# A change to a kernel

A Trainium2 kernel in raw Bass. Each change is traced through the code before it is run; then its result is given, and at the end why.

## The inputs

From the reference program:

~~~python
D_MODEL = 1024
BATCH = 1
SEQ = 256
DEPTH = 2
CTX_LEN = 256
GRID_W = 64
ROPE_BASE = 10000.0
EPS = 1e-6
Q_BLOCK = 128
MLA_HEADS = 8
MLA_Q_RANK = 256
MLA_KV_RANK = 128
MLA_NOPE = 64
MLA_ROPE = 32
MLA_V = 64
MLA_QK = MLA_NOPE + MLA_ROPE
CONV_CH = 512
CONV_W = 31
GQA_HEADS = 8
GQA_KV_HEADS = 2
GQA_HD = 64
N_BRANCH = 3
IN_SIZES = (MLA_Q_RANK, MLA_KV_RANK, MLA_ROPE, 2 * CONV_CH, GQA_HEADS * GQA_HD, GQA_KV_HEADS * GQA_HD, GQA_KV_HEADS * GQA_HD, N_BRANCH * D_MODEL)
D_IN = MLA_Q_RANK + MLA_KV_RANK + MLA_ROPE + 2 * CONV_CH + GQA_HEADS * GQA_HD + 2 * GQA_KV_HEADS * GQA_HD + N_BRANCH * D_MODEL
N_EXPERTS = 16
N_GROUPS = 4
EXPERTS_PER_GROUP = N_EXPERTS // N_GROUPS
TOP_K = 2
D_EXPERT = 512
kernel_name = "hybrid_mla_conformer_gqa_moe_dit"
_drawn_inputs = setup_inputs
def setup_inputs(seed: int = 0) -> dict:
    key = jax.random.key(seed)
    ks = jax.random.split(key, 32)
    cnt = [0]
    def nrm(shape, scale):
        k = ks[cnt[0]]
        cnt[0] += 1
        return scale * jax.random.normal(k, shape, jnp.float32)
    def gain(shape):
        return 1.0 + nrm(shape, 0.02)
    L, D, E, F = DEPTH, D_MODEL, N_EXPERTS, D_EXPERT
    return {
        'x': nrm((BATCH, SEQ, D), 1.0),
        'c': nrm((BATCH, D), 1.0),
        'ctx': nrm((BATCH, CTX_LEN, D), 1.0),
        'c_ctx': nrm((D,), 1.0),
        'w_mod': nrm((L, D, 6 * D), 0.5 * D ** -0.5),
        'b_mod': nrm((L, 6 * D), 0.02),
        'norm1_g': gain((L, D)),
        'norm2_g': gain((L, D)),
        'w_in': nrm((L, D, D_IN), D ** -0.5),
        'mla_q_norm': gain((L, MLA_Q_RANK)),
        'mla_kv_norm': gain((L, MLA_KV_RANK)),
        'mla_w_uq': nrm((L, MLA_Q_RANK, MLA_HEADS * MLA_QK), MLA_Q_RANK ** -0.5),
        'mla_w_ukv': nrm((L, MLA_KV_RANK, MLA_HEADS * (MLA_NOPE + MLA_V)), MLA_KV_RANK ** -0.5),
        'mla_q_gain': gain((L, MLA_QK)),
        'mla_k_gain': gain((L, MLA_QK)),
        'mla_w_o': nrm((L, MLA_HEADS * MLA_V, D), (MLA_HEADS * MLA_V) ** -0.5),
        'conv_w': nrm((L, CONV_W, CONV_CH), CONV_W ** -0.5),
        'conv_b': nrm((L, CONV_CH), 0.02),
        'conv_ln_g': gain((L, CONV_CH)),
        'conv_ln_b': nrm((L, CONV_CH), 0.02),
        'conv_w_o': nrm((L, CONV_CH, D), CONV_CH ** -0.5),
        'gqa_q_gain': gain((L, GQA_HD)),
        'gqa_k_gain': gain((L, GQA_HD)),
        'gqa_w_o': nrm((L, GQA_HEADS * GQA_HD, D), (GQA_HEADS * GQA_HD) ** -0.5),
        'w_out': nrm((L, D, D), D ** -0.5),
        'router_w': nrm((D, E), D ** -0.5),
        'router_bias': nrm((E,), 0.01),
        'moe_w_gate': nrm((L, E, D, F), D ** -0.5),
        'moe_w_up': nrm((L, E, D, F), D ** -0.5),
        'moe_w_down': nrm((L, E, F, D), F ** -0.5),
    }
def setup_inputs(seed=0):
    import zlib
    import numpy as np
    out = dict(_drawn_inputs(seed))
    spreads = {}
    factors = {'norm1_g': 8.0,
     'mla_q_norm': 8.0,
     'mla_kv_norm': 4.573,
     'mla_q_gain': 8.0,
     'mla_k_gain': 8.0,
     'conv_b': 10.697,
     'conv_ln_g': 3.034,
     'conv_ln_b': 4.478,
     'gqa_q_gain': 8.0,
     'gqa_k_gain': 8.0}
    for name, (base, spread) in spreads.items():
        noise = np.random.default_rng([zlib.crc32(name.encode()), seed]).standard_normal(out[name].shape)
        drawn = base * np.exp(spread * noise) if base else spread * noise
        out[name] = __import__('jax').numpy.asarray(drawn.astype(out[name].dtype))
    for name, factor in factors.items():
        out[name] = (out[name] * factor).astype(out[name].dtype)
    return out
~~~

## The kernel

This version passes the check below. Parts that the changes do not touch are left out, as marked.

~~~python
from contextlib import ExitStack
import concourse.bass as bass
from concourse import mybir
P = 128
D, SEQ, CTX, DEPTH = 1024, 256, 256, 2
LT, CT = SEQ // P, CTX // P
NT = LT + CT
KC = D // P
D_MOD = 6 * D
QR, KVR, ROPE, NOPE, VD, H = 256, 128, 32, 64, 64, 8
QK = NOPE + ROPE
CC, CW = 512, 31
GH, GKV, GD = 8, 2, 64
NE, NG, EG, F = 16, 4, 4, 512
GRID_W = 64
EPS = 1e-6
HALF = 512
COL_CQ, COL_CONV, COL_GQ = 0, QR + KVR + ROPE, QR + KVR + ROPE + 2 * CC
COL_GK = COL_GQ + GH * GD
COL_GATE = COL_GK + 2 * GKV * GD
D_IN = COL_GATE + 3 * D
W_CQKV = QR + KVR + ROPE
ITEMS = 24
LISTW = ITEMS + 2
PADW = SEQ + CW - 1
ZEROED = 16 * 5
HEAD_A = GH + GKV + 1
# ... lines 28 to 30 left out
ALU = mybir.AluOpType
ACT = mybir.ActivationFunctionType
AX = mybir.AxisListType.X
C_ID, C_ROPE = 0, 128
ROPEW = 2 * (2 * 8) + 2 * (2 * 16)
C_ALL = C_ROPE + LT * ROPEW
R_S, R_MASK = 0, 1
R_TRI, R_ONES, R_TOK, R_EID, R_REV, R_GREV, R_IT, R_LT = 0, 128, 256, 260, 276, 292, 296, 304
R_ALL = R_LT + NE * NE
MODB, MODG = D_MOD // HALF, D_MOD // HALF // 4
MODSLOT = (1, 2, 3, 0)
MERGE = (2, 0)
MSLOT = (4, 5, 1, 2, 3, 0)
class Banks:
    def __init__(self, full, free):
        self.full, self.free = full, free
        self.uses = [0] * len(full)
        self.turn = {}
        self.at = {}
    def plan(self, key, banks):
        n = self.turn.get(banks, 0)
        self.turn[banks] = n + 1
        b = banks[n % len(banks)]
        self.at[key] = (b, self.uses[b])
        self.uses[b] += 1
    def wait_free(self, eng, key):
        b, k = self.at[key]
        if k:
            eng.wait_ge(self.free[b], k)
    def wait_full(self, eng, key):
        b, k = self.at[key]
        eng.wait_ge(self.full[b], k + 1)
    def wait_read(self, eng, key):
        b, k = self.at[key]
        eng.wait_ge(self.free[b], k + 1)
    def filled(self, ins, key):
        ins.then_inc(self.full[self.at[key][0]], 1)
    def read(self, ins, key):
        ins.then_inc(self.free[self.at[key][0]], 1)
def backbone(nc, a, consts, out):
    with ExitStack() as ctx:
        sem = lambda n: ctx.enter_context(nc.semaphore(n))
        ps = [ctx.enter_context(nc.psum_tensor(f"bank{i}", [P, HALF], F32)) for i in range(8)]
        base = (nc.sbuf_base + 63) // 64 * 64
        def sb(name, at, shape, dt=F32):
            return nc.alloc_sbuf_tensor_at(name, [P, *shape], dt, offset=base + 4 * at)
# ... lines 77 to 79 left out
        ypad = sb("ypad", o + 2048, [4, 2, PADW])
        cv = sb("cv", o + 2048 + 8 * PADW, [4, 2, SEQ])
        q_tm = sb("q_tm", o, [NT, H, QK])
        kfull = sb("kfull", o + 3072, [NT, H, QK])
        o += 2048 + 8 * PADW + 2048
        v_tm = sb("v_tm", o, [NT, H * VD])
        oT_mla = sb("oT_mla", o, [4, NT * P])
        o += 2048
        x_sb = sb("x_sb", o, [NT, D]); o += 4096
        hT = sb("hT", o, [KC, NT * P]); o += 4096
        rowA = sb("rowA", o, [2, D])
        rowB = sb("rowB", o + 2048, [2, D])
        merged = sb("merged", o, [NT, D]); o += 4096
# ... lines 93 to 110 left out
        rcst = sb("rcst", o - 1536, [R_ALL])
        def small(name, shape):
            nonlocal o
            t = sb(name, o, shape)
            n = 1
            for d in shape:
                n *= d
            o += (n + 7) // 8 * 8
            return t
# ... lines 120 to 123 left out
        convc = small("convc", [4, CW + 3])
# ... lines 125 to 131 left out
        ni = sb("ni", o + 24, [32], I32)
# ... lines 133 to 151 left out
        mods = sb("mods", m0 + 4 * W_CQKV + 1024, [D_MOD])
# ... lines 153 to 163 left out
        mod_d = nc.dram_tensor("mod_d", [2, DEPTH * D_MOD], F32, kind="Internal").ap()
        list_d = [nc.dram_tensor(f"list_d{l}", [P * LISTW, 1], U32, kind="Internal").ap() for l in range(DEPTH)]
        h2_d = [nc.dram_tensor(f"h2_d{l}", [(NT, LT)[l] * P, D], F32, kind="Internal").ap() for l in range(DEPTH)]
        y_d = [nc.dram_tensor(f"y_d{l}", [ITEMS * P, D], F32, kind="Internal").ap() for l in range(DEPTH)]
        ident = cst[:, C_ID:C_ID + P]
        bank = Banks([sem(f"bank_full{i}") for i in range(8)], [sem(f"bank_read{i}") for i in range(8)])
        s_cst, s_c, s_x, s_zero, s_out = sem("s_cst"), sem("s_c"), sem("s_x"), sem("s_zero"), sem("s_out")
        slab_in = [sem(f"slab_in{i}") for i in range(4)]
        mod_in = [sem(f"mod_in{i}") for i in range(4)]
        mod_full, mod_read = sem("mod_full"), sem("mod_read")
        mod_out = [sem(f"mod_out{i}") for i in range(MODG)]
        s_bias = sem("s_bias")
        s_silu_c, s_zset = sem("s_silu_c"), sem("s_zset")
        dve_step, act_step = sem("dve_step"), sem("act_step")
        names = ["pad", "sq", "sqm", "sqrt", "rows1", "rows2", "rows3", "rows4", "par", "h", "csq", "cn", "st", "nrm",
                 "nmax", "cvd", "lnv", "lns", "mg", "xm", "h2", "h2o", "rcst", "mask", "ni", "xf", "scat"]
        S = [{n: sem(f"{n}{l}") for n in names} for l in range(DEPTH)]
        mnames = ["gu", "sig", "h", "xt", "xtA", "xtD", "ht", "htA", "y", "yA", "yD", "cur"]
        M = [{n: sem(f"moe_{n}{l}") for n in mnames} for l in range(DEPTH)]
        m_in = [[sem(f"moe_in{l}_{i}") for i in range(6)] for l in range(DEPTH)]
# ... lines 184 to 186 left out
        QT = [NT, LT]
        keys_of = [(0, NT) if t < LT else (LT, NT) for t in range(NT)]
        def slabs(l):
            T = QT[l] - 1
            def win(c0, w):
                return [(w_cols(a["w_in"][l], c0, w), w)]
            def gates(b):
                for hf in range(2):
                    yield f"g{b}{hf}", win(COL_GATE + b * D + hf * HALF, HALF), (l, "g", b, hf, T)
            def branch(b):
                w = a[("mla_w_o", "conv_w_o", "gqa_w_o")[b]]
                yield f"o{b}", [(w[l].rearrange("(k p) n -> p k n", p=P), None)], (l, "o", b, 1, T)
# ... lines 199 to 211 left out
        def w_cols(w, c0, n):
            return w[:, c0:c0 + n].rearrange("(k p) n -> p k n", p=P)
# ... lines 214 to 221 left out
        def wait_slab(eng, l, name):
            slot, v = slab_at[l, name]
            eng.wait_ge(slab_in[slot], v)
            return slab[slot]
        lo, hi = (0, 1, 2, 3), (4, 5, 6, 7)
        def attn_units(l):
            return [(h, t) for h in range(H) for t in range(QT[l])]
        def plan_layer(l):
            T = QT[l]
# ... lines 231 to 292 left out
            bank.plan((l, "place"), (1,))
            if l + 1 < DEPTH:
                for j in range(MODB):
                    bank.plan((l, "mod", j), (2, 3, 6, 7))
        def par_count(l):
            return 16 * (11 if l == 0 else 10)
        def attn_order(l, kind):
            U = attn_units(l)
            yield 0, "head"
            for i in range(len(U) + 3):
                if i + 1 < len(U) and U[i + 1][1] == 0:
                    yield U[i + 1][0], "head"
                if i < len(U):
                    yield i, "s"
                if 2 <= i <= len(U) + 1:
                    yield i - 2, "pT"
                if i >= 3:
                    yield i - 3, "pv"
        for l in range(DEPTH):
            plan_layer(l)
        def load_expert(sp, l, slot, kind, w):
            src = w.rearrange("o (k p) n -> p (o k) n", p=P)
            dst = slab[slot][:] if kind < 2 else slab[slot][:].rearrange("p (k j) n -> p k (j n)", k=4)
            sp.dma_start(dst, src).then_inc(m_in[l][slot], 16)
        def store_item(sp, l, m, u, item):
            sp.wait_ge(m["yA"], item + 2)
            sp.wait_ge(m["yD"], item + 2)
            sp.dma_start(y_d[l][bass.ds(item * P, P), :], yg[:, u, :]).then_inc(m_yo[l][u], 16)
        block = ctx.enter_context(nc.Block())
        @block.sync
        def _(sp):
# ... lines 324 to 327 left out
            with sp.Fori(0, MODG) as i:
                for u in range(4):
                    sp.wait_ge(mod_read, 4 * i + (u + 1))
                    sp.dma_start(slab[u][:], w_v[:, :, bass.ds((4 * i + u) * HALF, HALF)]).then_inc(mod_in[u], 16)
            for l in range(DEPTH):
                mine = [q for q in slab_plan if q[0] == l]
                for n, (_, name, src, slot, loads, last) in enumerate(mine):
                    if n >= 4:
                        bank.wait_full(sp, mine[n - 4][5])
                    elif l and n == 1:
                        for t in range(NT):
                            sp.wait_ge(m_yk[t], 32 * l)
                    elif l == 0:
                        sp.wait_ge(mod_read, MODB + 1 + slot)
                    if name == "up":
                        flat = slab[slot][:].rearrange("p k n -> p (k n)")
                        uq = a["mla_w_uq"][l].rearrange("(k p) n -> p k n", p=P)
# ... lines 345 to 354 left out
                def load_item(u, e):
                    for kind, w in enumerate(("moe_w_gate", "moe_w_up", "moe_w_down")):
                        yield kind, MSLOT[3 * u + kind], a[w][l][e]
                slot_last = {1: mine[13][5], 2: mine[14][5], 3: mine[15][5], 0: mine[16][5], 4: mine[12][5], 5: mine[12][5]}
                for u in range(2):
                    for kind, slot, w in load_item(u, slice(u, u + 1)):
                        bank.wait_full(sp, slot_last[slot])
                        load_expert(sp, l, slot, kind, w)
                        if (u, kind) == (0, 1) and l + 1 < DEPTH:
                            w_v = a["w_mod"][l + 1].rearrange("(k p) n -> p k n", p=P)
                            for j in range(MODB):
# ... lines 366 to 368 left out
                                slot_last[at] = (l, "mod", j)
                sp.wait_ge(S[l]["ni"], 1)
                pairs = sp.value_load(ni[0:1, ITEMS:ITEMS + 1], min_val=NE // 2, max_val=ITEMS // 2)
                with sp.Fori(1, pairs) as q:
# ... lines 373 to 384 left out
        def _(pe):
            def fill(key, mms):
                bank.wait_free(pe, key)
                ins = None
                for ins in mms:
                    pass
                bank.filled(ins, key)
            def pb(key):
                return ps[bank.at[key][0]]
            pe.wait_ge(s_cst, 16)
            pe.wait_ge(s_c, 32)
            pe.transpose(ps[7][:, 0:2 * KC], crow[0:2 * KC, :], ident[0:2 * KC, 0:2 * KC]).then_inc(mod_full, 1)
            pe.wait_ge(s_silu_c, 2)
            with pe.Fori(0, MODG) as i:
                for u in range(4):
                    pe.wait_ge(mod_in[u], 16 * i + 16)
                    pe.wait_ge(mod_read, 4 * i + (u + 1))
                    for k in range(KC):
                        mm = pe.matmul(ps[u][0:2, :], sT[:, k:2 * KC:KC], slab[u][:, k, :], start=k == 0, stop=k == KC - 1)
                    mm.then_inc(mod_full, 1)
            def transposes(key, parts, rows=P):
                bank.wait_free(pe, key)
                for src, c in parts:
                    k, n = src.shape[0], src.shape[-1]
                    mm = pe.transpose(pb(key)[0:n, c:c + k], src, ident[0:k, 0:k])
                bank.filled(mm, key)
            def product(key, lhs, rhs, n, c=0, rows=P):
                bank.wait_free(pe, key)
                for k in range(len(lhs)):
                    mm = pe.matmul(pb(key)[0:rows, c:c + n], lhs[k], rhs[k], start=k == 0, stop=k == len(lhs) - 1)
                bank.filled(mm, key)
            for l in range(DEPTH):
                T, s = QT[l], S[l]
                def h_transposes(t):
                    pe.wait_ge(s["h"], t + 1)
                    for hf in range(2):
                        transposes((l, "h", t, hf), [(htile[:, t % 2, (4 * hf + c) * P:(4 * hf + c + 1) * P], c * P) for c in range(4)])
                def project(name, t, w, key=None):
                    sl = wait_slab(pe, l, name)
                    product(key or (l, name, t), [hT[:, k, t * P:(t + 1) * P] for k in range(KC)], [sl[:, k, 0:w] for k in range(KC)], w)
                for t in range(T):
                    h_transposes(t)
                    bank.wait_read(pe, (l, "h", t, 0))
                    bank.wait_read(pe, (l, "h", t, 1))
                    project("b1", t, CC)
                for t in range(T):
                    project("b2", t, CC)
                for t in range(T, NT):
                    h_transposes(t)
# ... lines 434 to 452 left out
                for c in range(3):
                    tiles = range(T) if c < 2 else range(NT)
                    transposes((l, "cT", c), [(cqkv[:, t, c * P:(c + 1) * P], t * P) for t in tiles])
                pe.wait_ge(s["cvd"], 4)
                for t in range(T):
                    r = (t % LT) * P
# ... lines 459 to 477 left out
                def branch(b, hf, t):
                    oT = (oT_mla, zT, oT_gqa)[b]
                    wo = wait_slab(pe, l, f"o{b}")[:].rearrange("p (k j) n -> p k (j n)", k=4)
                    product((l, "o", b, hf, t), [oT[:, c, t * P:(t + 1) * P] for c in range(4)],
                            [wo[:, c, hf * HALF:(hf + 1) * HALF] for c in range(4)], HALF)
# ... lines 483 to 487 left out
                U = attn_units(l)
# ... lines 489 to 535 left out
                def h2_transposes(t):
                    pe.wait_ge(s["h2"], t + 1)
                    for hf in range(2):
                        transposes((l, "h2", t, hf), [(htile[:, t % 2, (4 * hf + c) * P:(4 * hf + c + 1) * P], c * P) for c in range(4)])
# ... lines 540 to 546 left out
                def modulation(js):
                    for j in js if l + 1 < DEPTH else ():
                        at = MODSLOT[j % 4]
                        pe.wait_ge(mod_in[at], 16 * (MODG + j // 4 + 1))
                        product((l, "mod", j), [sT[:, k:2 * KC:KC] for k in range(KC)], [slab[at][:, k, :] for k in range(KC)], HALF, rows=2)
# ... lines 552 to 580 left out
                def gather_T(item, u):
                    pe.wait_ge(m_xg[l][u], item)
                    for hf, X in enumerate((X0, X1)):
                        for c in range(4):
                            mm = pe.transpose(X[:, c * P:(c + 1) * P], xg[:, u, (4 * hf + c) * P:(4 * hf + c + 1) * P], ident)
                        mm.then_inc(m["xt"], 1)
# ... lines 587 to 623 left out
        def _(act):
            steps = [0]
            def step(ins):
                ins.then_inc(act_step, 1)
                steps[0] += 1
                act.wait_ge(act_step, steps[0])
            def copy_of(key, dst, src):
                bank.wait_full(act, key)
                bank.read(act.activation(dst, src, ACT.Copy), key)
            def pb(key):
                return ps[bank.at[key][0]]
            act.wait_ge(mod_full, 1)
            act.activation(csig[:], ps[7][:, 0:2 * KC], ACT.Sigmoid).then_inc(s_silu_c, 1)
            act.wait_ge(mod_full, 4)
            act.dma_start(x_sb[:, 0:LT, :], a["x"].rearrange("o (t p) d -> p (o t) d", p=P)).then_inc(s_x, 16)
            act.dma_start(x_sb[:, LT:NT, :], a["ctx"].rearrange("o (t p) d -> p (o t) d", p=P)).then_inc(s_x, 16)
            def modulation_out(l, g):
                w = D_MOD // MODG
                act.dma_start(mod_d[:, l * D_MOD + g * w:l * D_MOD + (g + 1) * w], mods[0:2, g * w:(g + 1) * w]).then_inc(mod_out[g], 16)
            for l in range(DEPTH):
                T, s, m = QT[l], S[l], M[l]
                def square(n, t):
                    if n:
                        act.wait_ge(s["sq"], n)
                    act.activation(junk[:], x_sb[:, t, :], ACT.Square, accum_out=ssum[:, 0, t:t + 1]).then_inc(s["sq"], 1)
                def root(n, t):
                    act.wait_ge(s["sqm"], n + 1)
                    act.activation(ssum[:, 2, t:t + 1], ssum[:, 1, t:t + 1], ACT.Sqrt).then_inc(s["sqrt"], 1)
                def h_copies(name, t):
                    for hf in range(2):
                        key = (l, name, t, hf)
                        copy_of(key, hT[:, 4 * hf:4 * hf + 4, t * P:(t + 1) * P], pb(key)[:].rearrange("p (c n) -> p c n", c=4))
                def conv_input_gates():
                    for t in range(T):
                        key = (l, "b2", t)
                        bank.wait_full(act, key)
                        if t >= 2:
                            bank.wait_read(act, (l, "b1", t - 2))
                        bank.read(act.activation(sgt[:, t % 2, :], pb(key)[:], ACT.Sigmoid), key)
                if l == 0:
                    act.wait_ge(s_x, 32)
                    for t in range(NT):
                        square(t, t)
                    for g in range(MODG):
                        act.wait_ge(mod_read, 4 * (g + 1) + 4)
                        modulation_out(l, g)
                    for t in range(NT):
                        root(t, t)
                    for t in range(T):
                        h_copies("h", t)
                    conv_input_gates()
                    for g in range(MODG):
                        act.wait_ge(mod_out[g], 16)
                else:
# ... lines 678 to 708 left out
                def conv_gate(hf):
                    for t in range(T):
                        key = (l, "g", 1, hf, t)
                        bank.wait_full(act, key)
                        bank.read(act.activation(merged[:, t, hf * HALF:(hf + 1) * HALF], pb(key)[:], ACT.Sigmoid), key)
# ... lines 714 to 741 left out
                act.activation(stat[:, :, HEAD_A:35], stat[:, :, HEAD_A:35], ACT.Sqrt).then_inc(s["st"], 1)
                U = attn_units(l)
                for kind in ("gqa", "mla"):
                    d = QK if kind == "mla" else GD
                    kslot = (lambda h: h % 2) if kind == "mla" else (lambda h: h // 4)
                    scale = float(d) ** -0.5
                    for i, stage in attn_order(l, kind):
                        key = (l, kind, stage, i)
                        if stage == "head":
                            if kind == "mla" or i % 4 == 0:
                                key = (l, kind, "kT", i)
                                copy_of(key, headT[0:d, kslot(i), 1, :], pb(key)[0:d, :])
                            continue
                        h, t = U[i]
                        n = keys_of[t][1] - keys_of[t][0]
                        if stage == "s":
                            act.wait_ge(s["nmax"], (len(U) if kind == "mla" else 0) + i + 1)
                            bank.wait_full(act, key)
                            if i >= 2:
# ... lines 761 to 787 left out
                def h2_store(t):
                    if t not in stored:
                        stored.append(t)
                        act.wait_ge(s["h2"], t + 1)
                        act.dma_start(h2_d[l][t * P:(t + 1) * P, :], htile[:, t % 2, :]).then_inc(s["h2o"], 16)
# ... lines 793 to 822 left out
                with act.Fori(0, pairs) as q:
                    for u in range(2):
                        done = 2 * q + (u + 1)
                        act.wait_ge(m["gu"], 4 * q + (2 * u + 1))
                        act.wait_ge(m["h"], done)
                        act.activation(sg[:, u, :], ps[2][:], ACT.Silu).then_inc(m["sig"], 1)
                        act.wait_ge(m["xt"], 4 * q + (2 * u + 3))
                        act.activation(xgT[:, 1 - u, 0:4, :], X0[:].rearrange("p (c n) -> p c n", c=4), ACT.Copy).then_inc(m["xtA"], 1)
# ... lines 831 to 840 left out
        def _(dve):
            steps = [0]
            def step(ins):
                ins.then_inc(dve_step, 1)
                steps[0] += 1
                dve.wait_ge(dve_step, steps[0])
            def pb(key):
                return ps[bank.at[key][0]]
            TT, TS, STT, RED = dve.tensor_tensor, dve.tensor_scalar, dve.scalar_tensor_tensor, dve.tensor_reduce
            dve.sem_inc(mod_read, 4)
            dve.memset(zero[:], 0).then_inc(s_zset, 1)
            dve.wait_ge(s_silu_c, 1)
            TT(sT[:], ps[7][:, 0:2 * KC], csig[:], ALU.mult).then_inc(s_silu_c, 1)
            def mean(l, n, t):
                dve.wait_ge(S[l]["sq"], n + 1)
                TS(ssum[:, 1, t:t + 1], ssum[:, 0, t:t + 1], 1.0 / D, EPS, ALU.mult, ALU.add).then_inc(S[l]["sqm"], 1)
            dve.wait_ge(s_bias, 16)
            with dve.Fori(0, MODG) as i:
                for u in range(4):
                    dve.wait_ge(mod_full, 4 * i + (u + 2))
                    cols = mods[0:2, bass.ds((4 * i + u) * HALF, HALF)]
                    TT(cols, ps[u][0:2, :], cols, ALU.add).then_inc(mod_read, 1)
            for l in range(DEPTH):
                T, s, m = QT[l], S[l], M[l]
                def scales(k, rows, n_rows, n):
                    dve.wait_ge(S[k][rows], n_rows)
                    for r in range(n):
                        ins = STT(out=rowA[:, r, :], in0=rowA[:, r, :], scalar=1.0, in1=normg[:], op0=ALU.add, op1=ALU.mult)
                    step(ins)
                def normalise(k, n, t, free, done):
                    dve.wait_ge(S[k]["sqrt"], n + 1)
                    step(dve.reciprocal(ssum[:, 2, t:t + 1], ssum[:, 2, t:t + 1]))
                    free(k, t)
                    step(STT(out=htile[:, t % 2, :], in0=x_sb[:, t, :], scalar=ssum[:, 2, t:t + 1], in1=rowA[:, t // LT, :],
                             op0=ALU.mult, op1=ALU.mult))
                    TT(htile[:, t % 2, :], htile[:, t % 2, :], rowB[:, t // LT, :], ALU.add).then_inc(S[k][done], 1)
                def free1(k, t):
                    if t >= 2:
                        bank.wait_full(dve, (k, "h", t - 2, 1))
                if l == 0:
                    for t in range(NT):
                        mean(0, t, t)
                    scales(0, "rows1", 16 * 5, 2)
                    for t in range(NT):
                        normalise(0, t, t, free1, "h")
                    for g in range(MODG):
                        dve.wait_ge(mod_out[g], 16)
                for t in range(T):
                    key = (l, "b1", t)
                    bank.wait_read(dve, (l, "b2", t))
                    bank.wait_full(dve, key)
# ... lines 892 to 897 left out
                def cn():
                    dve.wait_ge(s["csq"], 2)
                    TS(cstat[:, :, 0:1], cstat[:, :, 0:1], 1.0 / QR, EPS, ALU.mult, ALU.add)
                    TS(cstat[:, :, 1:2], cstat[:, :, 1:2], 1.0 / KVR, EPS, ALU.mult, ALU.add).then_inc(s["csq"], 1)
                    dve.wait_ge(s["csq"], 4)
                    step(dve.reciprocal(cstat[:], cstat[:]))
                    for t in range(NT):
                        if t < T:
                            TS(cqkv[:, t, 0:QR], cqkv[:, t, 0:QR], cstat[:, t, 0:1], None, ALU.mult)
                        ins = TS(cqkv[:, t, QR:QR + KVR], cqkv[:, t, QR:QR + KVR], cstat[:, t, 1:2], None, ALU.mult)
                    ins.then_inc(s["cn"], 1)
                ns = T // LT
                for pair in ((0, 1), (2, 3)):
                    tap = {}
                    for w in range(CW):
                        for c in pair:
                            src = ypad[:, c, 0:ns, w:w + SEQ]
                            acc = cv[:, c, 0:ns, :]
                            if w == 0:
                                bank.wait_read(dve, (l, "yT", c))
                                ins = TS(acc, src, convc[:, c, 0:1], convc[:, c, CW:CW + 1], ALU.mult, ALU.add)
                            else:
                                dve.wait_ge(dve_step, tap[c])
                                ins = STT(out=acc, in0=src, scalar=convc[:, c, w:w + 1], in1=acc, op0=ALU.mult, op1=ALU.add)
                            if w < CW - 1:
                                ins.then_inc(dve_step, 1)
                                steps[0] += 1
                                tap[c] = steps[0]
                            else:
                                ins.then_inc(s["cvd"], 1)
                    if pair[0] == 0:
                        cn()
                for t in range(T):
                    bank.wait_full(dve, (l, "cvb", t))
# ... lines 932 to 935 left out
                step(ins)
                TS(mv[:, 0:T, 1:2], mv[:, 0:T, 1:2], EPS, None, ALU.add).then_inc(s["lnv"], 1)
                dve.wait_ge(s["lns"], 1)
                step(dve.reciprocal(mv[:, 0:T, 1:2], mv[:, 0:T, 1:2]))
# ... lines 940 to 942 left out
                def heads(x, d):
                    return x.rearrange("p (h d) -> p h d", d=d)
                def parts_a(t):
                    parts = [(heads(gkv[:, t, 0:GKV * GD], GD), 8, 10, 2 * QK + GD, GD, heads(gkv[:, t, 0:GKV * GD], GD), 16, 32),
                             (heads(cqkv[:, t, QR + KVR:W_CQKV], ROPE), 10, 11, QK + NOPE, ROPE, heads(kpe[:, t, :], ROPE), 8, 0)]
                    if t < T:
                        parts += [(heads(gq[:, t, :], GD), 0, 8, 2 * QK, GD, heads(gq[:, t, :], GD), 16, 32)]
                    return parts
                def parts_b(t):
                    parts = [(kfull[:, t, :, 0:NOPE], 19, 27, QK, NOPE, kfull[:, t, :, 0:NOPE], 0, 0)]
                    if t < T:
                        parts += [(q_tm[:, t, :, 0:NOPE], 11, 19, 0, NOPE, q_tm[:, t, :, 0:NOPE], 0, 0),
                                  (q_tm[:, t, :, NOPE:QK], 27, 35, NOPE, ROPE, q_tm[:, t, :, NOPE:QK], 8, 0)]
                    return parts
# ... lines 957 to 1003 left out
                def conv_branch(hf):
                    for t in range(T):
                        key = (l, "o", 1, hf, t)
                        bank.wait_read(dve, (l, "g", 1, hf, t))
                        bank.wait_full(dve, key)
                        dst = merged[:, t, hf * HALF:(hf + 1) * HALF]
                        bank.read(TT(dst, pb(key)[:], dst, ALU.mult), key)
# ... lines 1011 to 1031 left out
                U = attn_units(l)
# ... lines 1033 to 1071 left out
                def free2(k, t):
                    if t >= 2:
                        bank.wait_full(dve, (k, "h2", t - 2, 1))
                        dve.wait_ge(s["h2o"], 32)
# ... lines 1076 to 1093 left out
                def modulation(js):
                    if l + 1 < DEPTH:
                        for j in js:
                            key = (l, "mod", j)
                            bank.wait_full(dve, key)
                            cols = mods[0:2, j * HALF:(j + 1) * HALF]
                            bank.read(TT(cols, pb(key)[0:2, :], cols, ALU.add), key)
# ... lines 1101 to 1106 left out
                W = T * NE
                def r(n_=1):
                    k = slots[0]
                    slots[0] += n_
                    return r1[:, k:k + n_, :].rearrange("p k n -> p (k n)")
                def te(x, k=T):
                    return x[:, 0:k * NE].rearrange("p (t e) -> p t e", e=NE)
                def bc(x, n_, w_):
                    return x[:, 0:n_].unsqueeze(2).to_broadcast([P, n_, w_])
# ... lines 1116 to 1130 left out
                def first_largest(out_, x, n_, w_, rev):
                    v = lambda y: y[:, 0:n_ * w_].rearrange("p (n w) -> p n w", w=w_)
                    step(RED(k1[:, 0:n_], v(x), AX, ALU.max))
                    step(TT(v(k2), v(x), bc(k1, n_, w_), ALU.is_equal))
                    step(TT(v(k2), v(k2), rcst[:, rev:rev + w_].unsqueeze(1).to_broadcast([P, n_, w_]), ALU.mult))
                    step(RED(k1[:, 0:n_], v(k2), AX, ALU.max))
                    step(TT(v(out_), v(k2), bc(k1, n_, w_), ALU.is_equal))
                first_largest(gm, gs, T, NG, R_GREV)
                pen = a1
                BIG = 1e30
# ... lines 1141 to 1158 left out
                def picked(row, table):
                    for k in range(2):
                        ins = TT(p4[:, k], oh4[:, k], table, ALU.mult)
                    step(ins)
                    for k in range(2):
                        ins = RED(res[:, row * 8 + k * T:row * 8 + (k + 1) * T], p4[:, k], AX, ALU.add)
                    step(ins)
                    return res[:, row * 8:row * 8 + 2 * T]
# ... lines 1167 to 1182 left out
                big = r(4)
                b3 = big[:, 0:NE * NE].rearrange("p (e f) -> p e f", f=NE)
                ob, incl = cnt[:, 2 * NE:3 * NE], cnt[:, 3 * NE:4 * NE]
                step(TT(b3, rcst[:, R_LT:R_LT + NE * NE].rearrange("p (e f) -> p e f", f=NE), over.unsqueeze(1).to_broadcast([P, NE, NE]), ALU.mult))
                step(RED(ob, b3, AX, ALU.add))
                step(TT(incl, ob, over, ALU.add))
                V = incl[:, NE - 1:NE]
                fl = r()
                npair = fl[:, 0:1]
                step(TS(npair, V, 1.0, float(NE // 2), ALU.is_ge, ALU.add))
                for x in (3.0, 5.0, 7.0):
                    step(STT(out=npair, in0=V, scalar=x, in1=npair, op0=ALU.is_ge, op1=ALU.add))
                i3 = big[:, 0:8 * NE].rearrange("p (e f) -> p e f", f=NE)
                step(TT(i3, incl.unsqueeze(1).to_broadcast([P, 8, NE]), rcst[:, R_IT:R_IT + 8].unsqueeze(2).to_broadcast([P, 8, NE]), ALU.is_le))
                step(RED(fl[:, 8:16], i3, AX, ALU.add))
                TS(ni[:, NE:ITEMS], fl[:, 8:16], float(NE - 1), None, ALU.min)
                dve.tensor_copy(ni[:, 0:NE], rcst[:, R_EID:R_EID + NE])
                TS(ni[:, ITEMS + 2:ITEMS + 3], npair, 4.0, -2.0, ALU.mult, ALU.add)
                TS(ni[:, ITEMS + 3:ITEMS + 4], npair, 4.0, 2.0, ALU.mult, ALU.add)
                TS(ni[:, ITEMS + 1:ITEMS + 2], npair, 16.0, 16.0, ALU.mult, ALU.add)
                dve.tensor_copy(ni[:, ITEMS:ITEMS + 1], npair).then_inc(s["ni"], 1)
                p_ = picked(1, te(pos))
                e_ = picked(2, rcst[:, R_EID:R_EID + NE].unsqueeze(1).to_broadcast([P, T, NE]))
                b_ = picked(3, ob.unsqueeze(1).to_broadcast([P, T, NE]))
                gt, j_, it, sl = (res[:, 8 * k:8 * k + 2 * T] for k in (4, 5, 6, 7))
                step(TS(gt, p_, float(P), None, ALU.is_ge))
                step(STT(out=j_, in0=p_, scalar=float(2 * P), in1=gt, op0=ALU.is_ge, op1=ALU.add))
# ... lines 1210 to 1214 left out
                step(STT(out=sl, in0=j_, scalar=-float(P), in1=p_, op0=ALU.mult, op1=ALU.add))
                for k in range(2):
                    cols = slice(k * T, (k + 1) * T)
                    STT(out=rowY[:, k, 0:T], in0=it[:, cols], scalar=float(P), in1=sl[:, cols], op0=ALU.mult, op1=ALU.add)
                    ins = STT(out=rowL[:, k, 0:T], in0=sl[:, cols], scalar=float(LISTW), in1=it[:, cols], op0=ALU.mult, op1=ALU.add)
                ins.then_inc(s["mask"], 1)
                modulation(range(4, MODB))
                if l + 1 < DEPTH:
                    for g in range(MODG):
                        dve.wait_ge(mod_out[g], 32)
                UP, X1, Y1 = ps[3], ps[5], ps[0]
                for name in ("h", "yD"):
                    dve.sem_inc(m[name], 1)
                pairs = dve.value_load(ni[0:1, ITEMS:ITEMS + 1], min_val=NE // 2, max_val=ITEMS // 2)
                dve.wait_ge(m["xt"], 2)
                dve.tensor_copy(xgT[:, 0, 4:8, :], X1[:].rearrange("p (c n) -> p c n", c=4)).then_inc(m["xtD"], 1)
                with dve.Fori(0, pairs) as q:
                    for u in range(2):
                        done = 2 * q + (u + 1)
                        dve.wait_ge(m["gu"], 4 * q + (2 * u + 2))
# ... lines 1235 to 1255 left out
        def _(pool):
            def spread(dst, row, done):
                pool.dma_start(dst, row.to_broadcast([dst.shape[0], row.shape[-1]])).then_inc(done, 16)
            def mod_row(l, which, r):
                return mod_d[r:r + 1, l * D_MOD + which * D:l * D_MOD + (which + 1) * D]
            def parameters(l):
                par = S[l]["par"]
                pool.dma_start(crows[0:CW, :], a["conv_w"][l]).then_inc(par, 16)
                for k, name in enumerate(("conv_b", "conv_ln_g", "conv_ln_b")):
                    pool.dma_start(crows[CW + k:CW + k + 1, :], a[name][l:l + 1, :]).then_inc(par, 16)
                spread(qkg[:, 0:QK], a["mla_q_gain"][l:l + 1, :], par)
                spread(qkg[:, QK:2 * QK], a["mla_k_gain"][l:l + 1, :], par)
# ... lines 1268 to 1274 left out
            def rows1(l):
                spread(normg[:], a["norm1_g"][l:l + 1, :], S[l]["rows1"])
                pool.wait_ge(mod_out[0], 16 * (l + 1))
                for r in range(2):
                    spread(rowA[:, r, :], mod_row(l, 1, r), S[l]["rows1"])
                    spread(rowB[:, r, :], mod_row(l, 0, r), S[l]["rows1"])
            spread(mods[0:2, :], a["b_mod"][0:1, :], s_bias)
            parameters(0)
            pool.dma_start(rw[:], a["router_w"].rearrange("(k p) e -> p k e", p=P)).then_inc(s_zero, 16)
            pool.memset(ypad[:], 0.0).then_inc(S[0]["pad"], 1)
            rows1(0)
            pool.wait_ge(s_zset, 1)
            for l in range(DEPTH):
                pool.dma_start(list_d[l].rearrange("(p w) o -> p (w o)", p=P), zero[:]).then_inc(s_zero, 16)
            for l in range(DEPTH):
                T, s, m = QT[l], S[l], M[l]
                n = T // LT
                if l == 0:
                    pool.wait_ge(s["nrm"], 2)
                    pool.memset(normg[:], 0.0).then_inc(s_zset, 1)
                    pool.wait_ge(s_zset, 2)
                    for k in range(DEPTH):
                        rows = y_d[k][NE * P:ITEMS * P, :].rearrange("(i p) d -> p i d", p=P)
                        pool.dma_start(rows, normg[:].unsqueeze(1).to_broadcast([P, ITEMS - NE, D])).then_inc(s_zero, 16)
                bank.wait_full(pool, (l, "mla", "oT", 3))
                for g in range(1, MODG):
# ... lines 1301 to 1309 left out
                pool.wait_ge(s["xm"], 2 * T)
                pool.dma_start(rcst[:], consts[:, C_ALL:C_ALL + R_ALL]).then_inc(s["rcst"], 16)
                if l + 1 < DEPTH:
                    spread(mods[0:2, :], a["b_mod"][l + 1:l + 2, :], s_bias)
# ... lines 1314 to 1316 left out
                for t in range(T):
                    for k in range(2):
                        pool.indirect_dma_start(list_d[l], bass.IndirectOffsetOnAxis(ap=rowL[:, k, t:t + 1], axis=0), toku[:, t:t + 1], None).then_inc(s["scat"], 16)
                pool.wait_ge(s["scat"], 32 * T)
                pool.wait_ge(s["h2o"], 16 * T)
# ... lines 1322 to 1326 left out
                def gather(u):
                    pool.indirect_dma_start(xg[:, u, :], None, h2_d[l], bass.IndirectOffsetOnAxis(ap=cur[:, u, 0:1], axis=0)).then_inc(m_xg[l][u], 16)
                def take(u, col):
                    return pool.tensor_copy(cur[:, u, 0:1], lst[:, col])
# ... lines 1331 to 1368 left out
_INS = ["x", "c", "ctx", "c_ctx", "w_mod", "b_mod", "norm1_g", "norm2_g", "w_in", "mla_q_norm", "mla_kv_norm", "mla_w_uq",
# ... lines 1370 to 1396 left out
def kernel(**inputs):
# ... lines 1398 to 1402 left out
    for name in _INS:
        v = _np.ascontiguousarray(inputs[name])
        arrays[f"in_{name}"] = v
        aps[name] = nc.dram_tensor(f"in_{name}", v.shape, mybir.dt.from_np(v.dtype), kind="ExternalInput").ap()
    v = constants()
    arrays["constants"] = v
    consts = nc.dram_tensor("constants", v.shape, F32, kind="ExternalInput").ap()
    out = nc.dram_tensor("out", (1, SEQ, D), F32, kind="ExternalOutput").ap()
# ... lines 1411 to 1413 left out
~~~

## The check

Each version is built for the chip and then run in the instruction-level simulator with its race detector on. The run must end, and the outputs must be finite and agree with the reference within bounds. A version can fail by a data race, a semaphore race, a deadlock, NaN or inf, wrong values, a read of memory that it has not written, or a refusal by the build. The simulator fills memory that was never written with NaN and refuses most reads of bytes that still belong to an earlier tile. The race detector takes semaphore waits and drains, with what follows from them, as order. Queue order serves between TensorE's matmuls and transposes, except in the row-tile case below; on another engine it does not order a compute instruction's write after an earlier compute instruction's read, whatever the distance. It also counts as data races, when nothing orders them, two engines on one PSUM bank and 32-partition quadrant, reads included; two matmuls from different row tiles of one tiling mode into one bank and quadrant; and two Pool instructions in which different Q7 cores both read or both write the same 16 partitions, the cores being counted from each operand's start partition. A wait on an engine's compute instruction covers its earlier compute instructions. Most reads of SBUF or PSUM bytes last written under another tensor's name are refused, padding included.

## Change 1, to the kernel above

~~~diff
--- before.py
+++ after.py
@@ -174,7 +174,7 @@
         mod_out = [sem(f"mod_out{i}") for i in range(MODG)]
         s_bias = sem("s_bias")
         s_silu_c, s_zset = sem("s_silu_c"), sem("s_zset")
-        dve_step, act_step = sem("dve_step"), sem("act_step")
+        dve_step, act_step, pool_step = sem("dve_step"), sem("act_step"), sem("pool_step")
         names = ["pad", "sq", "sqm", "sqrt", "rows1", "rows2", "rows3", "rows4", "par", "h", "csq", "cn", "st", "nrm",
                  "nmax", "cvd", "lnv", "lns", "mg", "xm", "h2", "h2o", "rcst", "mask", "ni", "xf", "scat"]
         S = [{n: sem(f"{n}{l}") for n in names} for l in range(DEPTH)]
@@ -296,16 +296,18 @@
                     bank.plan((l, "mod", j), (2, 3, 6, 7))
         def par_count(l):
             return 16 * (11 if l == 0 else 10)
-        def attn_order(l, kind):
+        def attn_order(l, kind, scores_last=False):
             U = attn_units(l)
             yield 0, "head"
             for i in range(len(U) + 3):
                 if i + 1 < len(U) and U[i + 1][1] == 0:
                     yield U[i + 1][0], "head"
-                if i < len(U):
+                if i < len(U) and not scores_last:
                     yield i, "s"
                 if 2 <= i <= len(U) + 1:
                     yield i - 2, "pT"
+                if i < len(U) and scores_last:
+                    yield i, "s"
                 if i >= 3:
                     yield i - 3, "pv"
         for l in range(DEPTH):
@@ -334,8 +336,8 @@
                 for n, (_, name, src, slot, loads, last) in enumerate(mine):
                     if n >= 4:
                         bank.wait_full(sp, mine[n - 4][5])
-                    elif l and n == 1:
-                        for t in range(NT):
+                    elif l and n < 2:
+                        for t in range(1) if n == 0 else range(1, NT):
                             sp.wait_ge(m_yk[t], 32 * l)
                     elif l == 0:
                         sp.wait_ge(mod_read, MODB + 1 + slot)
@@ -424,6 +426,8 @@
                     product(key or (l, name, t), [hT[:, k, t * P:(t + 1) * P] for k in range(KC)], [sl[:, k, 0:w] for k in range(KC)], w)
                 for t in range(T):
                     h_transposes(t)
+                    if l == 0 and t == 0:
+                        pe.wait_ge(mod_read, 4 + MODB)
                     bank.wait_read(pe, (l, "h", t, 0))
                     bank.wait_read(pe, (l, "h", t, 1))
                     project("b1", t, CC)
@@ -665,10 +669,11 @@
                     for t in range(NT):
                         square(t, t)
                     for g in range(MODG):
+                        if g == MODG - 1:
+                            for t in range(NT):
+                                root(t, t)
                         act.wait_ge(mod_read, 4 * (g + 1) + 4)
                         modulation_out(l, g)
-                    for t in range(NT):
-                        root(t, t)
                     for t in range(T):
                         h_copies("h", t)
                     conv_input_gates()
@@ -745,7 +750,7 @@
                     d = QK if kind == "mla" else GD
                     kslot = (lambda h: h % 2) if kind == "mla" else (lambda h: h // 4)
                     scale = float(d) ** -0.5
-                    for i, stage in attn_order(l, kind):
+                    for i, stage in attn_order(l, kind, scores_last=True):
                         key = (l, kind, stage, i)
                         if stage == "head":
                             if kind == "mla" or i % 4 == 0:
@@ -855,7 +860,7 @@
                 dve.wait_ge(S[l]["sq"], n + 1)
                 TS(ssum[:, 1, t:t + 1], ssum[:, 0, t:t + 1], 1.0 / D, EPS, ALU.mult, ALU.add).then_inc(S[l]["sqm"], 1)
             dve.wait_ge(s_bias, 16)
-            with dve.Fori(0, MODG) as i:
+            with dve.Fori(0, MODG - 1) as i:
                 for u in range(4):
                     dve.wait_ge(mod_full, 4 * i + (u + 2))
                     cols = mods[0:2, bass.ds((4 * i + u) * HALF, HALF)]
@@ -882,6 +887,11 @@
                         mean(0, t, t)
                     scales(0, "rows1", 16 * 5, 2)
                     for t in range(NT):
+                        if t == 2:
+                            for u in range(4):
+                                dve.wait_ge(mod_full, MODB - 4 + u + 2)
+                                cols = mods[0:2, (MODB - 4 + u) * HALF:(MODB - 3 + u) * HALF]
+                                TT(cols, ps[u][0:2, :], cols, ALU.add).then_inc(mod_read, 1)
                         normalise(0, t, t, free1, "h")
                     for g in range(MODG):
                         dve.wait_ge(mod_out[g], 16)
@@ -907,7 +917,7 @@
                         ins = TS(cqkv[:, t, QR:QR + KVR], cqkv[:, t, QR:QR + KVR], cstat[:, t, 1:2], None, ALU.mult)
                     ins.then_inc(s["cn"], 1)
                 ns = T // LT
-                for pair in ((0, 1), (2, 3)):
+                for pair in ((0, 1), (2,)):
                     tap = {}
                     for w in range(CW):
                         for c in pair:
@@ -1186,21 +1196,6 @@
                 step(TT(b3, rcst[:, R_LT:R_LT + NE * NE].rearrange("p (e f) -> p e f", f=NE), over.unsqueeze(1).to_broadcast([P, NE, NE]), ALU.mult))
                 step(RED(ob, b3, AX, ALU.add))
                 step(TT(incl, ob, over, ALU.add))
-                V = incl[:, NE - 1:NE]
-                fl = r()
-                npair = fl[:, 0:1]
-                step(TS(npair, V, 1.0, float(NE // 2), ALU.is_ge, ALU.add))
-                for x in (3.0, 5.0, 7.0):
-                    step(STT(out=npair, in0=V, scalar=x, in1=npair, op0=ALU.is_ge, op1=ALU.add))
-                i3 = big[:, 0:8 * NE].rearrange("p (e f) -> p e f", f=NE)
-                step(TT(i3, incl.unsqueeze(1).to_broadcast([P, 8, NE]), rcst[:, R_IT:R_IT + 8].unsqueeze(2).to_broadcast([P, 8, NE]), ALU.is_le))
-                step(RED(fl[:, 8:16], i3, AX, ALU.add))
-                TS(ni[:, NE:ITEMS], fl[:, 8:16], float(NE - 1), None, ALU.min)
-                dve.tensor_copy(ni[:, 0:NE], rcst[:, R_EID:R_EID + NE])
-                TS(ni[:, ITEMS + 2:ITEMS + 3], npair, 4.0, -2.0, ALU.mult, ALU.add)
-                TS(ni[:, ITEMS + 3:ITEMS + 4], npair, 4.0, 2.0, ALU.mult, ALU.add)
-                TS(ni[:, ITEMS + 1:ITEMS + 2], npair, 16.0, 16.0, ALU.mult, ALU.add)
-                dve.tensor_copy(ni[:, ITEMS:ITEMS + 1], npair).then_inc(s["ni"], 1)
                 p_ = picked(1, te(pos))
                 e_ = picked(2, rcst[:, R_EID:R_EID + NE].unsqueeze(1).to_broadcast([P, T, NE]))
                 b_ = picked(3, ob.unsqueeze(1).to_broadcast([P, T, NE]))
@@ -1218,6 +1213,21 @@
                     STT(out=rowY[:, k, 0:T], in0=it[:, cols], scalar=float(P), in1=sl[:, cols], op0=ALU.mult, op1=ALU.add)
                     ins = STT(out=rowL[:, k, 0:T], in0=sl[:, cols], scalar=float(LISTW), in1=it[:, cols], op0=ALU.mult, op1=ALU.add)
                 ins.then_inc(s["mask"], 1)
+                V = incl[:, NE - 1:NE]
+                fl = r()
+                npair = fl[:, 0:1]
+                step(TS(npair, V, 1.0, float(NE // 2), ALU.is_ge, ALU.add))
+                for x in (3.0, 5.0, 7.0):
+                    step(STT(out=npair, in0=V, scalar=x, in1=npair, op0=ALU.is_ge, op1=ALU.add))
+                i3 = big[:, 0:8 * NE].rearrange("p (e f) -> p e f", f=NE)
+                step(TT(i3, incl.unsqueeze(1).to_broadcast([P, 8, NE]), rcst[:, R_IT:R_IT + 8].unsqueeze(2).to_broadcast([P, 8, NE]), ALU.is_le))
+                step(RED(fl[:, 8:16], i3, AX, ALU.add))
+                TS(ni[:, NE:ITEMS], fl[:, 8:16], float(NE - 1), None, ALU.min)
+                dve.tensor_copy(ni[:, 0:NE], rcst[:, R_EID:R_EID + NE])
+                TS(ni[:, ITEMS + 2:ITEMS + 3], npair, 4.0, -2.0, ALU.mult, ALU.add)
+                TS(ni[:, ITEMS + 3:ITEMS + 4], npair, 4.0, 2.0, ALU.mult, ALU.add)
+                TS(ni[:, ITEMS + 1:ITEMS + 2], npair, 16.0, 16.0, ALU.mult, ALU.add)
+                dve.tensor_copy(ni[:, ITEMS:ITEMS + 1], npair).then_inc(s["ni"], 1)
                 modulation(range(4, MODB))
                 if l + 1 < DEPTH:
                     for g in range(MODG):
@@ -1289,6 +1299,14 @@
             for l in range(DEPTH):
                 T, s, m = QT[l], S[l], M[l]
                 n = T // LT
+                bank.wait_read(pool, (l, "conv_cols"))
+                bank.wait_read(pool, (l, "yT", 3))
+                acc = cv[:, 3, 0:n, :]
+                pool.tensor_scalar(acc, ypad[:, 3, 0:n, 0:SEQ], convc[:, 3, 0:1], convc[:, 3, CW:CW + 1], ALU.mult, ALU.add).then_inc(pool_step, 1)
+                for w in range(1, CW):
+                    pool.wait_ge(pool_step, l * (CW - 1) + w)
+                    pool.scalar_tensor_tensor(out=acc, in0=ypad[:, 3, 0:n, w:w + SEQ], scalar=convc[:, 3, w:w + 1], in1=acc,
+                                              op0=ALU.mult, op1=ALU.add).then_inc(pool_step if w < CW - 1 else s["cvd"], 1)
                 if l == 0:
                     pool.wait_ge(s["nrm"], 2)
                     pool.memset(normg[:], 0.0).then_inc(s_zset, 1)
~~~

### Trace

1. Hunks in order.
 - `pool_step`: one new semaphore.
 - `attn_order(..., scores_last)`: optional swap of "s" and "pT" within a trip.
 - SP slab loop, layer 1: n=0 waits on `m_yk[0]`, n=1 on `m_yk[1..3]`.
 - PE: wait on `mod_read` 16 after the first `h_transposes`.
 - ACT: `root` moved inside the `modulation_out` loop, at g=2.
 - ACT attention uses `scores_last=True`.
 - DVE modulation `Fori` runs 2 trips instead of 3; the last four adds sit before `normalise` t=2.
 - DVE convolution loses c=3.
 - DVE `ni` block moves after the `mask` increment.
 - Pool gains the c=3 convolution: `ypad`, `cv`, `convc`, `pool_step`, `cvd`.

2. Do the modulation counts still agree? MODB = 6144/512 = 12 and MODG = 3. The first PE transpose puts `mod_full` at 1; matmul j raises it to j+2. Trips i=0,1 cover j=0..7. The moved adds wait on `MODB - 4 + u + 2` = 10+u, which is j=8+u plus 2. Columns (8+u)*512 to (9+u)*512 are the missing ones. `mod_read` starts at 4 and still ends at 16. PE for j=11 needs 12, which j=7 gives. Counts hold.

3. Can the start of layer 0 block? ACT squares, waits on `mod_read` 8 and 12 (both from the DVE loop), and sends groups 0 and 1. At g=2 it runs four roots, needing `sqm` 1..4. DVE issues the four means right after its loop, needing only `sq`. DVE `scales` needs `rows1` = 80; Pool's `rows1` needs `mod_out[0]`, sent after `mod_read` 8. `mod_row` 1 and 0 are columns 0..2047, exactly group 0. `normalise` t=0,1 need `sqrt` 2, and `free1` does nothing below t=2. The adds follow, `mod_read` reaches 16, and ACT sends group 2. There is no cycle; the line `if g == MODG - 1` ahead of that wait is what breaks one.

4. The increment of `h` to 1 used to imply that all reads of ps[0..3] were finished. It no longer does for j=8..11. PE may issue transposes (l,"h",0,0) and (…,1) while DVE still reads ps[0..3]. Are those two keys planned on banks 0-3? That planning is in `plan_layer`, left out. After them PE stops at `pe.wait_ge(mod_read, 4 + MODB)`, so every later use is behind the adds. Only the first two transposes are open, and the printed lines neither show nor exclude an overlap. Bank 7 was read by both its readers before PE passed `s_silu_c` 2.

5. Does that PE wait deadlock? The adds depend on `normalise` 0 and 1, which need nothing from PE beyond matmuls already issued. `normalise` 2 waits on the full of h,0,1, issued before the PE wait. ACT's h copies come after its g=2 wait, which 16 opens. SP slots open at 13+slot, raised by the last adds, and PE needs the slabs only afterwards. Closed.

6. DMA of groups 0 and 1 out of `mods` beside the moved adds: columns 0..4095 against 4096..6143, disjoint. Group 2 leaves after `mod_read` 16.

7. ACT's new attention order. At trip i PE does s(i), pT(i-2), pv(i-3); ACT does pT(i-2), then s(i). PE's pT(i-2) needs ACT's s(i-2), taken two trips earlier. Of ACT's score reads, PE's s(i), which precedes it, can need only an earlier one, also taken before. At trip 2, ACT has done s(0) and s(1) before pT(0); PE has issued s(2) and pT(0). At the end, trips len(U) and len(U)+1 emit pT but no "s", as before. Head copies stay first. The waits after `if i >= 2:` are left out; any wait on pT(i-2) there is now met earlier. No cycle follows.

8. SP in layer 1: n=0 formerly had no wait, n=1 waited on t=0..3. The new pair waits on the same four values, 32 each, the first one sooner. `m_yk` comes from the layer 0 combination, whose item stores precede on SP, so slab 0 of layer 1 cannot be needed for it. This is only stricter.

9. Pool convolution counts. w=0 increments `pool_step`, then w=1..29: 30 per layer. The wait `l * (CW - 1) + w` is 1 for the first follower, 15 mid-way, 30 for w=30; in layer 1 it is 31..60. Each accumulator read follows completion of the write before it. w=30 increments `cvd`. DVE gives three (c=0,1,2), Pool one: `pe.wait_ge(s["cvd"], 4)` needs all four, so whichever comes last is covered.

10. Pool inputs. `bank.wait_read(pool, (l, "conv_cols"))` covers `convc`, and the yT 3 wait covers the `ypad` data, as the DVE loop relies on for its channels. Pads of layer 0 come from Pool's own memset, and its order with the yT copy is on left-out lines. Slices reach w=30 plus 256 = 286 = PADW, in bounds. All operands start at partition 0, so each Q7 core stays in its own 16 partitions; the Trainium skill on GPSIMD gives that mapping. Everything is SBUF, and no PSUM is touched. The Trainium skill does not say that Pool refuses a scalar-tensor-tensor.

11. Overlays: `kfull` spans o+3072..o+6144 words; `ypad` c=3 is 3764..4336 and `cv` c=3 is 5872..6384. Could a writer of `kfull` now run over Pool's reads? DVE no longer precedes these by its own order, but it waits on (l,"cvb",t), which PE issues behind `cvd` 4. The up products sit after that on PE too. In layer 1, Pool's write of `cv` waits on yT 3, a PE result later than PE's layer 0 reads of `kfull`. Layer 1's `convc` rewrite follows PE work behind layer 0's `cvd`.

12. Pool deadlock: the conv block precedes the former first waits (`nrm` 2, then oT 3). In layer 1 the old first wait was already later than the convolution, so parameters were issued earlier. In layer 0 Pool's zero fill is merely delayed; the conv inputs need only loads issued before the loop.

13. `ni` block: `incl` is in `cnt` columns, `big` is a reserved slot, and `fl = r()` takes its slot later. Each dependent operation keeps `step`. `mask` no longer follows `ni`; SP waits on `S[l]["ni"]` itself. The waits of Pool, ACT and PE before their loads of `ni` are left out, and so is any early reuse of `rcst` after `mask`.

14. Weighing: no printed line yields a failure. The riskiest new access is Pool's c=3 chain over the overlaid `cv`/`ypad`, closed by `pe.wait_ge(s["cvd"], 4)`. What stays open is the bank of the first h transposes (a race if low) and a consumer leaning on `mask` for `ni`. The forecast is a pass.

Verdict before the run: it passes the check (chance of passing: 75 in 100).

### Result

The version was refused by the build.

~~~text
ValueError: I-8550: Engine Pool is invalid for TensorScalarPtr instruction. Must be DVE. A scalar_tensor_tensor runs only on the Vector engine (DVE), and the compiler refuses the program. Use nc.vector.scalar_tensor_tensor
  line 1429, in kernel: backbone(nc, aps, consts, out)
  line 1265, in backbone: @block.gpsimd
  line 1308, in _: pool.scalar_tensor_tensor(out=acc, in0=ypad[:, 3, 0:n, w:w + SEQ], scalar=convc[:, 3, w:w + 1], in1=acc,
~~~

## Trying a fix

The message refuses `pool.scalar_tensor_tensor` at line 1308: its TensorScalarPtr form belongs to the Vector engine alone. Change 1 moved channel 3 of the convolution to Pool and carried the DVE form with it, for w = 1 to 30. Step 10 of the trace had waved the instruction through. The build reached it only after the `pool.tensor_scalar` of w = 0, which raised no complaint.

A repair has to supply the product and the sum as two Pool instructions, a place for 2*256 words of product, and a wait between all dependent pairs. `q_tm` tile 0 offers 768 words. It lies below `ypad` and `cv`, and its own writers likely follow `pe.wait_ge(s["cvd"], 4)`. Moving channel 3 back to DVE would undo the change. No other printed Pool line uses this instruction.

~~~diff
--- before.py
+++ after.py
@@ -1305,7 +1305,9 @@
                 pool.tensor_scalar(acc, ypad[:, 3, 0:n, 0:SEQ], convc[:, 3, 0:1], convc[:, 3, CW:CW + 1], ALU.mult, ALU.add).then_inc(pool_step, 1)
                 for w in range(1, CW):
-                    pool.wait_ge(pool_step, l * (CW - 1) + w)
-                    pool.scalar_tensor_tensor(out=acc, in0=ypad[:, 3, 0:n, w:w + SEQ], scalar=convc[:, 3, w:w + 1], in1=acc,
-                                              op0=ALU.mult, op1=ALU.add).then_inc(pool_step if w < CW - 1 else s["cvd"], 1)
+                    prod = q_tm[:, 0, :, :].rearrange("p h d -> p (h d)")[:, 0:n * SEQ].rearrange("p (n s) -> p n s", s=SEQ)
+                    pool.wait_ge(pool_step, 2 * l * (CW - 1) + 2 * w - 1)
+                    pool.tensor_scalar(prod, ypad[:, 3, 0:n, w:w + SEQ], convc[:, 3, w:w + 1], None, ALU.mult).then_inc(pool_step, 1)
+                    pool.wait_ge(pool_step, 2 * l * (CW - 1) + 2 * w)
+                    pool.tensor_tensor(acc, acc, prod, ALU.add).then_inc(pool_step if w < CW - 1 else s["cvd"], 1)
                 if l == 0:
                     pool.wait_ge(s["nrm"], 2)
~~~

For channel 3, Pool now issues only tensor-scalar and tensor-tensor instructions. `pool_step` gains 1 + 30 + 29 = 60 per layer, so the waits run 1 to 60 and 61 to 120, each before a dependent read or an overwrite of the product. The new risk is the scratch: whatever shares its words must be dead once yT 3 is read, which rests on left-out lines. The open points of change 1, such as the banks of the first h transposes, could still show. A pass is more likely than not. Chance of passing: 69 in 100.

The patched version failed with a data race.

~~~text
RaceCondition: Single-core race (core 0)
READ(ni_97) without proper synchronization with prior op WRITE(ni_97) which is DVE instruction #1340, but this READ is only synchronized with DVE instructions through #1334.
Prior Instruction I-8449 : DVE TensorCopy out=[dt.int32@ni_97_set+24:[[32, 128], [1, 1]]] in=[dt.float32@r1_112_set+1664:[[2048, 128], [1, 1]]]  update:S[ni1]++1
Current Instruction I-8453 : DVE TensorLoad out=[R[DVE_tmp_load_ni_97_8452]] in=[dt.int32@ni_97_set+24:[[32, 1], [1, 1]]] 
~~~

### A second try, on top of the first

The run shows the first cause right and its patch working: the build accepts Pool's pair, and a second fault of change 1 now appears. In layer 1, as `ni1` tells, the `tensor_copy` into `ni[:, ITEMS:ITEMS + 1]` is DVE #1340, and the `dve.value_load` of that word is ordered only through #1334. The six `ni` writes, #1335 to #1340, carry no `step`, so #1334 is the stepped RED before them.

Formerly `picked` and the later stepped operations stood between. Change 1 moved the block behind `mask`, and in layer 1 `modulation` and the `mod_out` waits issue nothing. The load needs a wait for the copy's own increment. `s["ni"]` at 1, which SP already uses, supplies it without moving the block back.

~~~diff
--- before.py
+++ after.py
@@ -1236,4 +1236,5 @@
                 for name in ("h", "yD"):
                     dve.sem_inc(m[name], 1)
+                dve.wait_ge(s["ni"], 1)
                 pairs = dve.value_load(ni[0:1, ITEMS:ITEMS + 1], min_val=NE // 2, max_val=ITEMS // 2)
                 dve.wait_ge(m["xt"], 2)
~~~

The wait follows the increment in DVE's own queue, so it cannot deadlock, and it covers #1335 to #1340. Each layer has its own `ni` semaphore, and the wait changes no count. The run had already gone through layer 0, with its Pool convolution, and into the routing of layer 1 without another report. What remains is layer 1's item loop, where other engines likely repeat layer 0's waits, and the values at the end. Chance of passing: 88 in 100.

The patched version passed the check.

The pass confirms the split on Pool and DVE's wait on `s["ni"]`. Together they cure both faults for the check, and the patched version was not run on a chip. That the words of `q_tm` tile 0 are free was a guess at left-out lines; the run bears it out. "would undo the change": it would undo only its convolution part.

## Why change 1 failed

The rule that decides the first fault comes from the build's message: scalar-tensor-tensor is an instruction of DVE alone. Before the change these lines were safe because channel 3 ran in DVE's own loop, as `STT`. The refused build exercised no semaphore or data order.

The second rule is the race detector's: DVE's queue order does not order a read into a register after DVE's earlier write; a wait or a drain must. Before the change the later `step` calls gave that wait unasked.

On a chip. The build refuses this version, so no program exists and nothing reaches a chip.

The trace in hindsight. Step 10 went wrong. It put the right question, whether Pool takes a scalar-tensor-tensor, and closed it without evidence. The printed code shows this form only as DVE's `STT` before the change, while the Pool lines shown are DMAs, `memset` and `tensor_copy`. Nothing in them showed that the engine has it.

Step 13 is also incomplete. It looked at the loads of `ni` by Pool, ACT and PE and passed over DVE's own, which is printed: `pairs = dve.value_load(ni[0:1, ITEMS:ITEMS + 1], ...)`. It noted that each dependent operation keeps `step`, but the last write of the block has none, and the block now ends the stepped work. Step 14 is therefore false where it says that no printed line yields a failure. The first patched build let the run get as far as this race. The patched version closes it with `dve.wait_ge(s["ni"], 1)`.

To carry over. When an operation is moved from the Vector engine to Pool, check that this exact instruction form is accepted on Pool, and count missing evidence as an open risk. When a block that ends in an unwaited write is moved later on its engine, check that engine's own next read of it in every layer.
